# A change to a kernel

A Trainium2 kernel in Tile for eight cores. Each change is traced through the code before it is run; then its result is given, and at the end why.

## The inputs

From the reference program:

~~~python
D_MODEL = 1024
BATCH = 1
SEQ = 256
DEPTH = 2
HEAD_DIM = 64
N_HEADS_A = 8
N_KV_A = 2
HPG_A = N_HEADS_A // N_KV_A
N_HEADS_B = 8
N_HEADS = N_HEADS_A + N_HEADS_B
WIDTH_A = N_HEADS_A * HEAD_DIM
WIDTH_B = N_HEADS_B * HEAD_DIM
MIX_WIDTH = WIDTH_A + WIDTH_B
KV_A = N_KV_A * HEAD_DIM
IN_SPLITS = (WIDTH_A, KV_A, KV_A, KV_A, KV_A, KV_A, KV_A, N_HEADS_A * 3, WIDTH_B, WIDTH_B, WIDTH_B)
IN_WIDTH = sum(IN_SPLITS)
CMP_LEN = 32
CMP_STRIDE = 16
CMP_HIDDEN = 256
SEL_BLOCK = 64
SEL_TOPK = 16
WIN_A = 512
NSA_QBLOCK = 64
DIL_PAIRS = ((128, 1), (512, 4), (2048, 16))
N_BUCKETS = 32
MAX_DISTANCE = 2048
D_FF = 2816
N_EXPERTS = 8
TOP_K = 2
D_FF_EXPERT = 3584
MOE_CHUNK = 256
RMS_EPS = 1e-6
NEG = -1e30
SCALE = HEAD_DIM ** -0.5
kernel_name = 'hymba_nsa_dilated_moe_trunk'
_drawn_inputs = setup_float32
def setup_float32(seed: int = 0) -> dict:
    key = jax.random.key(0)
    k = jax.random.split(key, 24)
    n_dense = (DEPTH + 1) // 2
    n_moe = DEPTH // 2
    def nrm(kk, shape, scale):
        return jax.random.normal(kk, shape, jnp.float32) * scale
    def gain(kk, shape):
        return 1.0 + 0.02 * jax.random.normal(kk, shape, jnp.float32)
    return {
        'x': nrm(k[0], (BATCH, SEQ, D_MODEL), 1.0),
        'rel_bias': nrm(k[1], (N_BUCKETS, N_HEADS), 0.5),
        'attn_norm': gain(k[2], (DEPTH, D_MODEL)),
        'w_in': nrm(k[3], (DEPTH, D_MODEL, IN_WIDTH), D_MODEL ** -0.5),
        'nsa_q_norm': gain(k[4], (DEPTH, HEAD_DIM)),
        'nsa_k_norm': gain(k[5], (DEPTH, 3, HEAD_DIM)),
        'cmp_pos': nrm(k[6], (DEPTH, 2, CMP_LEN, HEAD_DIM), 0.1),
        'cmp_w1': nrm(k[7], (DEPTH, 2, CMP_LEN * HEAD_DIM, CMP_HIDDEN), (CMP_LEN * HEAD_DIM) ** -0.5),
        'cmp_b1': nrm(k[8], (DEPTH, 2, CMP_HIDDEN), 0.01),
        'cmp_w2': nrm(k[9], (DEPTH, 2, CMP_HIDDEN, HEAD_DIM), CMP_HIDDEN ** -0.5),
        'dil_q_norm': gain(k[10], (DEPTH, HEAD_DIM)),
        'dil_k_norm': gain(k[11], (DEPTH, HEAD_DIM)),
        'out_norm': gain(k[12], (DEPTH, MIX_WIDTH)),
        'w_out': nrm(k[13], (DEPTH, MIX_WIDTH, D_MODEL), MIX_WIDTH ** -0.5),
        'ffn_norm': gain(k[14], (DEPTH, D_MODEL)),
        'ffn_w_gate': nrm(k[15], (n_dense, D_MODEL, D_FF), D_MODEL ** -0.5),
        'ffn_w_up': nrm(k[16], (n_dense, D_MODEL, D_FF), D_MODEL ** -0.5),
        'ffn_w_down': nrm(k[17], (n_dense, D_FF, D_MODEL), D_FF ** -0.5),
        'router_w': nrm(k[18], (n_moe, D_MODEL, N_EXPERTS), D_MODEL ** -0.5),
        'exp_w_gate': nrm(k[19], (n_moe, N_EXPERTS, D_MODEL, D_FF_EXPERT), D_MODEL ** -0.5),
        'exp_w_up': nrm(k[20], (n_moe, N_EXPERTS, D_MODEL, D_FF_EXPERT), D_MODEL ** -0.5),
        'exp_w_down': nrm(k[21], (n_moe, N_EXPERTS, D_FF_EXPERT, D_MODEL), D_FF_EXPERT ** -0.5),
    }
def setup_float32(seed=0):
    import zlib
    import numpy as np
    out = dict(_drawn_inputs(seed))
    spreads = {}
    factors = {'nsa_k_norm': 3.559, 'cmp_b1': 3.361, 'dil_q_norm': 2.712, 'dil_k_norm': 3.335}
    for name, (base, spread) in spreads.items():
        noise = np.random.default_rng([zlib.crc32(name.encode()), seed]).standard_normal(out[name].shape)
        drawn = base * np.exp(spread * noise) if base else spread * noise
        out[name] = jnp.asarray(drawn.astype(out[name].dtype))
    for name, factor in factors.items():
        out[name] = (out[name] * factor).astype(out[name].dtype)
    return out
def setup_inputs():
    return {k: jnp.asarray(v).astype(jnp.bfloat16) for k, v in setup_float32(0).items()}
~~~

## The kernel

This version passes the check below. Parts that the changes do not touch are left out, as marked.

~~~python
import contextlib
import math
import ml_dtypes
import numpy as np
import concourse.bass as bass
from concourse import mybir
AX = ("core_a", "core_b", "hbm")
GROUPS = [list(range(8))]
L = 2
NS = 96
EPS = 1e-6
NEG = -1e30
SYNC = mybir.DependencyInfo(mybir.DependencyClass.Sync, mybir.DependencyReason.DATA)
C_ID, C_BD, C_TRI, C_IOTA, C_END = 0, 128, 256, 384, 672
OHR = 36
# ... lines 16 to 31 left out
def _consts():
# ... lines 33 to 38 left out
    o = np.zeros((OHR, 514), np.float32)
# ... lines 40 to 57 left out
def kernel(tc, ins, outs):
    nc = tc.nc
    bf, f32, hf = mybir.dt.bfloat16, mybir.dt.float32, mybir.dt.float16
    AF, ALU = mybir.ActivationFunctionType, mybir.AluOpType
    ET = mybir.EngineType
    X = mybir.AxisListType.X
    V, S, T, P = nc.vector, nc.scalar, nc.tensor, nc.gpsimd
    out = outs[0]
    pid = nc.sync.partition_id()
    grp = pid // 4
# ... lines 68 to 75 left out
    dp = es.enter_context(tc.tile_pool(name="dram", bufs=1, space=bass.MemoryType.DRAM))
    def mm(o, l, r, start=True, stop=True, **kw):
        T.matmul(o, l, r, start=start, stop=stop, **kw)
    stream = []
    DEPTH = 4
    def sdma(out_ap, in_ap, eng=None):
        ins_ = (eng or nc.sync).dma_start(out=out_ap, in_=in_ap)
        if len(stream) >= DEPTH:
            tc.add_manual_dep(ins_.ins, stream[-DEPTH].ins.name, SYNC, reason="pace")
        stream.append(ins_)
# ... lines 86 to 91 left out
    cst = cp.tile([128, C_END], bf, name="cst_sb")
    ident = cst[:, C_ID:C_ID + 128]
    bdiag = cst[:, C_BD:C_BD + 128]
# ... lines 95 to 97 left out
    idh = cp.tile([128, 128], hf, name="idh")
    idf = cp.tile([128, 128], f32, name="idf")
    onef = cp.tile([128, 128], f32, name="onef")
    ones = cp.tile([128, 128], bf, name="ones")
    wsrc = cp.tile([128, 512], bf, name="wsrc")
    eps_t = cp.tile([128, 1], f32, name="eps_t")
    zero_t = cp.tile([128, 1], f32, name="zero_t")
    one_t = cp.tile([128, 1], f32, name="one_t")
    h_own = cp.tile([128, 2, 128], f32, name="h_own")
    biasA = cp.tile([128, 2, 256], bf, name="biasA")
    biasB = cp.tile([128, 2, 2, 256], bf, name="biasB")
    maskC = cp.tile([128, 2, 15], f32, name="maskC")
    gt = cp.tile([128, 32], f32, name="gt")
    ga = cp.tile([128, 8], f32, name="ga")
    posT = cp.tile([128, L, 32], f32, name="posT")
    wout = [cp.tile([128, 8, 128], bf, name=f"wout{l}") for l in range(L)]
    rwo = cp.tile([128, 8], bf, name="rwo")
    sel = cp.tile([128, 16], f32, name="sel")
# ... lines 116 to 119 left out
    for j in range(7):
        exp_keys.append(("d", j))
    exp_t = {}
    def load_exp(pool, key):
        kind, j = key
        if kind == "d":
            t = pool.tile([128, 4, 1024], bf, name=f"we_{kind}{j}")
            src = ins["exp_w_down"][0, 0, j * 512:(j + 1) * 512, :].rearrange("(b p) d -> p b d", p=128)
            n = 1
        else:
            t = pool.tile([128, 8, 512], bf, name=f"we_{kind}{j}")
            w = ins["exp_w_gate"] if kind == "g" else ins["exp_w_up"]
            src = w[0, 0, :, j * 512:(j + 1) * 512].rearrange("(k p) f -> p k f", p=128)
            n = 2
        exp_t[key] = t
        for a in range(4):
            sdma(t[:, a * n:(a + 1) * n, :], src[:, a * n:(a + 1) * n, :])
    early = contextlib.ExitStack()
    ep = early.enter_context(tc.sbuf_pool(name="early", bufs=1))
    psp = early.enter_context(tc.psum_pool(name="ps", bufs=7))
    def bank(name, dt=f32):
        return psp.tile([128, 512 if dt == f32 else 1024], dt, name=name, tag="b")
    wps = [None]
    def warm(n):
        if wps[0] is None:
            wps[0] = psp.tile([128, 512], f32, name="wps", tag="w", bufs=1)
        for _ in range(n):
            mm(wps[0][:], ones[:], wsrc[:])
    O_KC, O_VC, O_QA, O_QB, O_KS, O_KB, O_KW, O_VS, O_VW, O_VB, O_G = 0, 64, 128, 192, 256, 320, 384, 448, 512, 576, 640
    def win_tile():
        return ep.tile([128, 8, 643], bf, name="win", tag="win")
    def win_piece(t, l, dst, col, n=64):
        sdma(t[:, :, dst:dst + n], ins["w_in"][l, :, bass.ds(col, n)].rearrange("(k p) c -> p k c", p=128))
# ... lines 153 to 164 stand in the diff
        win_piece(t, l, O_G, 1280 + pid * 3, 3)
    def load_w1(l):
        t = ep.tile([128, 32, 256], bf, name="w1", tag="w1")
        for q in range(4):
            for i in range(2):
                sdma(t[i * 64:(i + 1) * 64, q * 8:(q + 1) * 8, :],
                     ins["cmp_w1"][l, i, q * 512:(q + 1) * 512, :].rearrange("(l d) h -> d l h", d=64))
        t2 = ep.tile([128, 2, 2, 64], bf, name="w2", tag="w2", bufs=2)
        sdma(t2[:], ins["cmp_w2"][l].rearrange("i (h p) d -> p i h d", p=128))
        return t, t2
    def load_wout(l):
        for a in range(2):
            sdma(wout[l][a * 64:(a + 1) * 64, :, :], ins["w_out"][l, a * 512:a * 512 + 512, :].rearrange("(k p) c -> p k c", p=64))
    man = tc.manual_schedule(engines={ET.PE, ET.Activation, ET.DVE, ET.SP})
    man.__enter__()
    S.preload_act_table_set("natural_log_exp_and_others")
    V.memset(eps_t[:], EPS)
    V.memset(zero_t[:], 0.0)
    V.memset(one_t[:], 1.0)
    P.memset(ones[:], 1.0)
    P.memset(wsrc[:], 1.0)
    P.memset(onef[:], 1.0)
    rows = ep.tile([32, 128], bf, name="rows")
    V.memset(rows[:], 0.0)
    xt = ep.tile([128, 2, 1024], bf, name="xt", tag="rec")
    xo = ep.tile([128, 2, 128], bf, name="xo")
    tblc = ep.tile([OHR, 2], bf, name="tblc")
    oh = ep.tile([OHR, 514], bf, name="oh")
    posn = ep.tile([32, L, 2, 64], bf, name="posn")
# ... lines 194 to 208 stand in the diff
    P.dma_start(out=rows[R_QN:R_QN + 2, 0:64], in_=ins["nsa_q_norm"][:, :])
    P.dma_start(out=rows[R_QN:R_QN + 2, 64:128], in_=ins["dil_q_norm"][:, :])
    P.dma_start(out=rows[R_NK:R_NK + 6, 0:64], in_=ins["nsa_k_norm"].rearrange("l j d -> j l d"))
    P.dma_start(out=rows[R_NK + 2:R_NK + 4, 64:128], in_=ins["dil_k_norm"][:, :])
    P.dma_start(out=rows[R_B1:R_B1 + 8, :], in_=ins["cmp_b1"].rearrange("l i (h p) -> (l i h) p", p=128))
    P.dma_start(out=rows[R_FN:R_FN + 8, :], in_=ins["ffn_norm"][1].rearrange("(k p) -> k p", p=128))
    nc.sync.dma_start(out=rows[R_OA:R_OA + 2, :], in_=ins["attn_norm"][:, bass.ds(pid * 128, 128)])
# ... lines 216 to 223 stand in the diff
    load_wout(0)
    wgu = ep.tile([128, 2, 8, 352], bf, name="wgu")
    wdn = ep.tile([128, 3, 1024], bf, name="wdn")
    for i, nm in enumerate(("ffn_w_gate", "ffn_w_up")):
        src = ins[nm][0].rearrange("(k p) f -> p k f", p=128)
        for a in range(2):
            sdma(wgu[:, i, a * 4:a * 4 + 4, :], src[:, a * 4:a * 4 + 4, :])
    FB = ((0, 128), (128, 128), (256, 96))
    for b, (o, n) in enumerate(FB):
        sdma(wdn[0:n, b, :], ins["ffn_w_down"][0, o:o + n, :])
    NE0 = 3
    for key in exp_keys[:NE0]:
# ... lines 236 to 247 stand in the diff
    st0 = ep.tile([128, 2], f32, name="st0")
# ... lines 249 to 267 stand in the diff
            T.transpose(pt[:, 32 + l * 32:64 + l * 32], posn[:, l, :, :].rearrange("s i d -> s (i d)"), ident[0:32, 0:32])
# ... lines 269 to 294 stand in the diff
    def rowcast(rc):
        dg = ep.tile([128, 2, 128], f32, name="dg", tag="dg")
        V.tensor_tensor(dg[:], idf[:].unsqueeze(1).to_broadcast([128, 2, 128]),
                        rc[:].unsqueeze(2).to_broadcast([128, 2, 128]), ALU.mult)
        def emit():
            rbp = bank("rbp")
            mm(rbp[:, 0:256], onef[:], dg[:].rearrange("p i t -> p (i t)"))
            return rbp
        return emit
    def sumstats(xg, lo, n, name, pool=None):
        st = (pool or ep).tile([128, n], f32, name=name, tag=name)
        V.tensor_reduce(st[:], xg[:, :, lo:lo + 2 * n].bitcast(f32).rearrange("p r c -> p c r"), axis=X, op=ALU.add)
        return st
    def attention(l, hT, st, win, w1, w2):
        t = lambda shape, dt, name, **kw: ep.tile(shape, dt, name=name, tag="at_" + name, **kw)
        rc = t([128, 2], f32, "rc")
        rsqrt(rc[:], st[:], 1.0 / 1024, eps_t[:])
        rowc = rowcast(rc)
        ee = t([128, 2], f32, "ee")
        P.tensor_scalar(ee[:], st[:], 64 * EPS / 1024, 64 * EPS * EPS, ALU.mult, ALU.add)
        eed = t([128, 2, 128], bf, "eed")
        P.tensor_tensor(eed[:], ident.unsqueeze(1).to_broadcast([128, 2, 128]),
                        ee[:].unsqueeze(2).to_broadcast([128, 2, 128]), ALU.mult)
        eed2 = eed[:].rearrange("p i t -> p (i t)")
        def proj(p, rows_, c0, off):
            for k in range(8):
                mm(p[0:rows_, c0:c0 + 256], win[:, k, off:off + rows_], hT[:, k, 0:256], k == 0, k == 7)
        kv = bank("kv")
        proj(kv, 128, 0, O_KC)
        hps = []
        z = t([128, 4, 15], f32, "z")
# ... lines 326 to 332 stand in the diff
        kvs = t([128, 256], f32, "kvs")
# ... lines 334 to 341 stand in the diff
            for s_ in range(32):
                for i in range(2):
                    mm(hps[i][:, h * 16:h * 16 + 15], w1[i * 64:(i + 1) * 64, s_, h * 128:(h + 1) * 128], blk[i * 64:(i + 1) * 64, s_, :], s_ == 0, s_ == 31)
        def hidden_pre():
# ... lines 346 to 354 stand in the diff
            V.tensor_scalar_add(z2[:], z2[:], 1.0)
            V.reciprocal(z2[:], z2[:])
            V.tensor_tensor(hid[:], z[:], z2[:], ALU.mult)
        nat = [None]
        def natural(i):
            if i == 0:
                nat[0] = bank("nat")
            for k in range(8):
                mm(nat[0][:, i * 256:i * 256 + 195], hT[:, k, i * 128:(i + 1) * 128], win[:, k, O_VS:O_VS + 195], k == 0, k == 7)
        kcp = vcp = kcr = None
        kcs = t([64, 15], bf, "kcs")
        kcr = t([64, 15], f32, "kcr")
        kcn = t([64, 15], hf, "kcn")
        vcn = t([15, 64], hf, "vcn")
        def kvc_mm():
            kcp_, vcp_ = bank("kcp"), bank("vcp")
            for h in range(2):
                mm(kcp_[0:64, 0:15], w2[:, 0, h, :], hid[:, h, :], h == 0, h == 1)
            for h in range(2):
                mm(vcp_[0:15, 0:64], hid[:, 2 + h, :], w2[:, 1, h, :], h == 0, h == 1)
            S.activation(kcs[:], kcp_[0:64, 0:15], AF.Square)
            return kcp_, vcp_
        def kvc_norm():
            s4 = bank("s4")
            mm(s4[0:64, 0:15], bdiag[0:64, 0:64], kcs[:])
            rsqrt(kcr[:], s4[0:64, 0:15], 1.0 / 64, eps_t[0:64, :])
# ... lines 381 to 400 stand in the diff
        S.activation(sqw[:], kwp[0:64, 0:256], AF.Square)
# ... lines 402 to 445 stand in the diff
            for i in range(2):
                n = 128 * (i + 1)
                o = s[:, i * 256:i * 256 + n]
                if b < 2:
                    mm(o, ident, biasA[:, i, 0:n], True, False)
                else:
                    mm(o, ident, biasB[:, 0, i, 0:n], True, False)
# ... lines 453 to 491 stand in the diff
            ptp = bank(f"pt{b}", hf)
            T.transpose(ptp[:, 0:128], pr[b][:, 0, 0:128], idh[:])
            T.transpose(ptp[:, 128:256], pr[b][:, 1, 0:128], idh[:])
# ... lines 495 to 545 stand in the diff
        V.tensor_copy(om[:, 256:264].bitcast(f32), so[:, 0:4])
        oG = ep.tile([128, 8, 264], hf, name="oG", tag="oG")
        warm(8)
        exchange(oG[:].bitcast(f32), om[:].bitcast(f32), "repeat", "R p f -> S p R f")
        pA, pB = bank("pA"), bank("pB")
        for i in range(2):
            for k in range(8):
                mm(pA[:, i * 128:(i + 1) * 128], oG[0:64, k, i * 128:(i + 1) * 128], wout[l][0:64, k, :], k == 0, k == 7)
                mm(pB[:, i * 128:(i + 1) * 128], oG[64:128, k, i * 128:(i + 1) * 128], wout[l][64:128, k, :], k == 0, k == 7)
        ro = sumstats(oG, 256, 4, "ro")
        rsqrt(ro[:], ro[:], 1.0 / 512, eps_t[:])
        for u, pp in ((0, pA), (1, pB)):
            for i in range(2):
                V.scalar_tensor_tensor(h_own[:, i, :], pp[:, i * 128:(i + 1) * 128], ro[:, 2 * i + u:2 * i + u + 1], h_own[:, i, :], ALU.mult, ALU.add)
    def send_h(grow):
        hx = ep.tile([128, 260], hf, name="hx", tag="hx")
        jk = ep.tile([128, 128], bf, name="jk", tag="jk")
        pth = bank("pth")
        for i in range(2):
            T.transpose(pth[:, i * 128:(i + 1) * 128], h_own[:, i, :], idf[:])
# ... lines 566 to 572 stand in the diff
    hG = send_h(R_OF)
    stf = sumstats(hG, 256, 2, "stf")
    rsqrt(stf[:], stf[:], 1.0 / 1024, eps_t[:])
    S.preload_act_table_set("silu_and_others")
    rowc = rowcast(stf)
    gu = []
    for b, (o, n) in enumerate(FB):
        p = bank(f"gu{b}")
        for i in range(2):
            for k in range(8):
                mm(p[0:n, i * 256:(i + 1) * 256], wgu[:, i, k, o:o + n], hG[:, k, 0:256], k == 0, k == 7)
        if b == 0:
            rbp = rowc()
            rbf = ep.tile([128, 256], f32, name="rbf", tag="at_rb")
            V.tensor_copy(rbf[:], rbp[:, 0:256])
        gu.append(p)
    fhid = ep.tile([128, 3, 256], hf, name="fhid")
    for b, (o, n) in enumerate(FB):
        a1 = ep.tile([128, 256], f32, name="fa1", tag="fa1", bufs=2)
        V.tensor_tensor(a1[0:n, :], gu[b][0:n, 0:256], rbf[0:n, :], ALU.mult)
        S.activation(a1[0:n, :], a1[0:n, :], AF.Silu)
        V.tensor_tensor(fhid[0:n, b, :], a1[0:n, :], gu[b][0:n, 256:512], ALU.mult)
    S.preload_act_table_set("natural_log_exp_and_others")
    part = ep.tile([128, 8, 2, 128], hf, name="part", tag="sc4")
    dn = {}
    for b, (o, n) in enumerate(FB[:2]):
        for i in range(2):
            for h in range(2):
                if b == 0:
                    dn[i, h] = bank(f"dn{i}{h}")
                mm(dn[i, h][:], fhid[0:n, b, i * 128:(i + 1) * 128], wdn[0:n, b, h * 512:(h + 1) * 512], b == 0, False)
    for i in range(2):
        for h in range(2):
            p = dn[i, h]
            mm(p[:], fhid[0:96, 2, i * 128:(i + 1) * 128], wdn[0:96, 2, h * 512:(h + 1) * 512], False, True)
            dst, src = part[:, h * 4:h * 4 + 4, i, :], p[:].rearrange("p (j d) -> p j d", j=4)
            if h:
                V.tensor_scalar_mul(dst, src, stf[:, i:i + 1])
# ... lines 611 to 617 stand in the diff
        mm(pr_[:, 0:256], idh[:], rec[:, k, :], k == 0, k == 7)
    h2 = h_own[:].rearrange("p i d -> p (i d)")
    V.tensor_tensor(h2, h2, pr_[:, 0:256], ALU.add)
    hG = send_h(R_OA + 1)
    V.tensor_copy(sel[:], selb[:])
    st1 = sumstats(hG, 256, 2, "st1")
    attention(1, hG, st1, win1, *w1_1)
    NX = 256 + 4 + 32
    mx_ = cp.tile([128, NX], hf, name="mxp")
    jk = ep.tile([128, 128], bf, name="jk", tag="jk")
    hTo = ep.tile([128, 256], hf, name="hTo")
    pth = bank("pth")
    for i in range(2):
        T.transpose(pth[:, i * 128:(i + 1) * 128], h_own[:, i, :], idf[:])
        S.activation(jk[:], h_own[:, i, :], AF.Square, accum_out=mx_[:, 256 + 2 * i:258 + 2 * i].bitcast(f32))
    V.tensor_scalar_mul(hTo[:], pth[:, 0:256], gt[:, R_OF + 1:R_OF + 2])
    lgq = bank("lgq")
    for i in range(2):
        mm(lgq[:, i * 8:i * 8 + 8], hTo[:, i * 128:(i + 1) * 128], rwo[:])
    S.copy(mx_[:, 0:256], h2)
    V.tensor_copy(mx_[:, 260:292].bitcast(f32), lgq[:, 0:16])
    early.close()
    late = contextlib.ExitStack()
    lp = late.enter_context(tc.sbuf_pool(name="late", bufs=1, reuse_waits="tile"))
    psp = late.enter_context(tc.psum_pool(name="ps2", bufs=7))
    wps[0] = None
# ... lines 644 to 656 stand in the diff
    eq = lt([128, 2, 8], "eq")
    rank = lt([128, 2], "rank")
    den = lt([128, 2], "den")
# ... lines 660 to 689 stand in the diff
    V.tensor_copy(pos[:], psx[:, 0:2])
    cnt = lt([1, 1], "cnt", mybir.dt.int32)
    V.tensor_copy(cnt[:], psx[0:1, 2:3])
    def dispatch(base):
        Pm = lp.tile([128, 2, NS], hf, name="Pm", tag="Pm")
        for i in range(2):
            V.tensor_scalar(Pm[:, i, :], iota[:, base:base + NS], pos[:, i:i + 1], rm[:, i:i + 1], ALU.is_equal, ALU.mult)
        XT = lp.tile([128, 8, NS], hf, name="XT", tag="XT")
        for q in range(2):
            p = bank("xsel")
            for kk in range(4):
# ... lines 701 to 703 left out
            V.tensor_tensor(XT[:, q * 4:q * 4 + 4, :], p[:, 0:4 * NS].rearrange("p (k s) -> p k s", k=4),
                            gt[:, R_FN + q * 4:R_FN + 4 + q * 4].unsqueeze(2).to_broadcast([128, 4, NS]), ALU.mult)
# ... lines 706 to 708 left out
    def gates_v(base):
        Pg = lp.tile([128, 2, NS], hf, name="Pg", tag="Pm")
        for i in range(2):
            V.tensor_scalar(Pg[:, i, :], iota[:, base:base + NS], pos[:, i:i + 1], gate[:, i:i + 1], ALU.is_equal, ALU.mult)
        return Pg
    def gates_t(Pg):
        pgt = bank("pgt", hf)
        for i in range(2):
            T.transpose(pgt[0:NS, i * 128:(i + 1) * 128], Pg[:, i, :], idh[:])
        PgT = lp.tile([NS, 256], hf, name="PgT", tag="PgT")
        V.tensor_copy(PgT[:], pgt[0:NS, 0:256])
        return PgT
    def experts(XT, mid=None):
        hidm = lp.tile([128, 28, NS], hf, name="hidm", tag="hidm")
        r = None
        for j in range(7):
            for q in range(2):
                p = bank("egu")
# ... lines 727 to 734 left out
                V.tensor_tensor(hidm[:, bb:bb + 2, :], sg[:].rearrange("p (b s) -> p b s", b=2), p[:, 2 * NS:4 * NS].rearrange("p (b s) -> p b s", b=2), ALU.mult)
            if j in (0, 2) and mid is not None:
                r = mid(j, r)
        yT = lp.tile([128, 8, NS], hf, name="yT", tag="yT")
        yp = bank("ytr", hf)
        def back(d):
            T.transpose(yp[0:NS, d * 128:(d + 1) * 128], yT[:, d, :], idh[:])
        for d in range(8):
            p = bank("ydn")
            for b in range(28):
                mm(p[:, 0:NS], exp_t[("d", b // 4)][:, b % 4, d * 128:(d + 1) * 128], hidm[:, b, :], b == 0, b == 27)
            (S.copy if d % 2 else V.tensor_copy)(yT[:, d, :], p[:, 0:NS])
# ... lines 747 to 749 left out
        y = lp.tile([NS, 1024], hf, name="y", tag="y")
        S.copy(y[:, 0:512], yp[0:NS, 0:512])
        V.tensor_copy(y[:, 512:1024], yp[0:NS, 512:1024])
        return y, r
    def scatter(y, PgT, acc):
        for h in range(2):
            for i in range(2):
                p = bank("sct")
                mm(p[:], PgT[:, i * 128:(i + 1) * 128], y[:, h * 512:(h + 1) * 512])
                dst, src = part[:, h * 4:h * 4 + 4, i, :], p[:].rearrange("p (j d) -> p j d", j=4)
                if acc:
                    V.tensor_tensor(dst, dst, src, ALU.add)
                else:
                    (S.copy if i else V.tensor_copy)(dst, src)
    def mid(j, r):
        if j == 2:
            return gates_t(r)
        V.tensor_scalar_add(den[:], den[:], 1.0)
        V.reciprocal(den[:], den[:])
        V.tensor_tensor(gate[:], gate[:], den[:], ALU.mult)
        V.tensor_tensor(gate[:], gate[:], msk[:], ALU.mult)
# ... lines 771 to 776 stand in the diff
    n_own = nc.values_load(cnt[0:1, 0:1], min_val=0, max_val=256)
    def overflow(base):
        XTo = dispatch(base)
        PgTo = gates(base)
        yo, _ = experts(XTo)
        scatter(yo, PgTo, True)
    with tc.If(n_own > NS, preferred_fallthrough_block=False):
        overflow(NS)
# ... lines 785 to 791 stand in the diff
        mm(pr_[:, 0:256], idh[:], rec[:, k, :], k == 0, k == 7)
    ob = lp.tile([128, 256], bf, name="ob")
    V.tensor_tensor(ob[:], h2, pr_[:, 0:256], ALU.add)
    fin = lp.tile([128, 2, 8, 128], bf, name="fin")
    exchange(fin[:], ob[:].rearrange("p (i d) -> p i d", i=2), "repeat", "R p i f -> S p i R f")
    nc.sync.dma_start(out=out[0].rearrange("(i p) d -> p i d", p=128), in_=fin[:].rearrange("p i r d -> p i (r d)"))
    man.__exit__(None, None, None)
    late.close()
    es.close()
~~~

## The check

Each version is built for the chip and then run in the instruction-level simulator with its race detector on. The run must end, and the outputs must be finite and agree with the reference within bounds. A version can fail by a data race, a semaphore race, a deadlock, NaN or inf, wrong values, a read of memory that it has not written, or a refusal by the build. The simulator fills memory that was never written with NaN and refuses most reads of bytes that still belong to an earlier tile. Tile gives a tile its slot at its first write; tiles of one tag take their slots in the order in which the code first writes them, while other ready work may be reordered; a deadlock over slots is found when the kernel is built.

## Change 1, to the kernel above

~~~diff
--- before.py
+++ after.py
@@ -153,12 +153,13 @@
     def win_kv(t, l):
         win_piece(t, l, O_KC, 512 + grp * 64)
         win_piece(t, l, O_VC, 640 + grp * 64)
-    def win_rest(t, l):
+    def win_qk(t, l):
         win_piece(t, l, O_QA, pid * 64)
         win_piece(t, l, O_QB, 1304 + pid * 64)
         win_piece(t, l, O_KS, 768 + grp * 64)
         win_piece(t, l, O_KB, 1816 + pid * 64)
         win_piece(t, l, O_KW, 1024 + grp * 64)
+    def win_v(t, l):
         win_piece(t, l, O_VS, 896 + grp * 64)
         win_piece(t, l, O_VW, 1152 + grp * 64)
         win_piece(t, l, O_VB, 2328 + pid * 64)
@@ -194,15 +195,14 @@
     selb = ep.tile([128, 16], bf, name="selb")
     rowa = ep.tile([8, 128], bf, name="rowa")
     S.dma_start(out=cst[:, 0:128], in_=d_const[:, 0:128])
-    for i in range(2):
-        S.dma_start(out=xt[:, i, :], in_=ins["x"][0, i * 128:(i + 1) * 128, :])
-        if i == 0:
-            S.dma_start(out=rowa[:], in_=ins["attn_norm"][0].rearrange("(k p) -> k p", p=128))
+    S.dma_start(out=xt[:, 0, :], in_=ins["x"][0, 0:128, :])
+    S.dma_start(out=rowa[:], in_=ins["attn_norm"][0].rearrange("(k p) -> k p", p=128))
+    S.dma_start(out=xt[:, 1, :], in_=ins["x"][0, 128:256, :])
     S.dma_start(out=cst[:, 128:C_END], in_=d_const[:, 128:C_END])
     win0 = win_tile()
     R_FN, R_ON, R_OA, R_OF, R_QN, R_NK, R_B1 = 0, 8, 10, 12, 14, 16, 22
+    nc.sync.dma_start(out=tblc[0:32, :], in_=ins["rel_bias"].rearrange("b (t h) -> b t h", t=2)[:, :, bass.ds(pid, 1)].rearrange("b t h -> b (t h)"))
     win_kv(win0, 0)
-    nc.sync.dma_start(out=tblc[0:32, :], in_=ins["rel_bias"].rearrange("b (t h) -> b t h", t=2)[:, :, bass.ds(pid, 1)].rearrange("b t h -> b (t h)"))
     P.dma_start(out=oh[:], in_=d_oh[:, :])
     P.dma_start(out=tblc[32:OHR, :], in_=d_oh[32:OHR, 512:514])
     P.dma_start(out=posn[:], in_=ins["cmp_pos"].rearrange("l i s d -> s l i d"))
@@ -216,8 +216,9 @@
     nc.sync.dma_start(out=rows[R_OF:R_OF + 2, :], in_=ins["ffn_norm"][:, bass.ds(pid * 128, 128)])
     nc.sync.dma_start(out=rows[R_ON:R_ON + 2, 0:64], in_=ins["out_norm"][:, bass.ds(pid * 64, 64)])
     nc.sync.dma_start(out=rows[R_ON:R_ON + 2, 64:128], in_=ins["out_norm"][:, bass.ds(512 + pid * 64, 64)])
+    win_qk(win0, 0)
     w1_0 = load_w1(0)
-    win_rest(win0, 0)
+    win_v(win0, 0)
     nc.sync.dma_start(out=xo[:], in_=ins["x"][0, :, bass.ds(pid * 128, 128)].rearrange("(i p) d -> p i d", p=128))
     nc.sync.dma_start(out=rwo[:], in_=ins["router_w"][0, bass.ds(pid * 128, 128), :])
     nc.sync.dma_start(out=selb[:], in_=d_sel[:, :][bass.ds(pid, 1), :].to_broadcast([128, 16]))
@@ -236,12 +237,13 @@
         load_exp(expw, key)
     win1 = win_tile()
     win_kv(win1, 1)
-    win_rest(win1, 1)
+    win_qk(win1, 1)
+    win_v(win1, 1)
     w1_1 = load_w1(1)
     load_wout(1)
     for key in exp_keys[NE0:NE]:
         load_exp(expw, key)
-    warm(7)
+    warm(13)
     pt = bank("rowaT", bf)
     T.transpose(pt[:, 0:8], rowa[:], ident[0:8, 0:8])
     V.tensor_copy(ga[:], pt[:, 0:8])
@@ -249,19 +251,39 @@
     junk = ep.tile([128, 1024], bf, name="junk", tag="hG")
     hT0 = ep.tile([128, 8, 256], hf, name="hT0", tag="sc4")
     for i in range(2):
-        p = bank("xT", bf)
-        for k in range(8):
-            T.transpose(p[:, k * 128:(k + 1) * 128], xt[:, i, k * 128:(k + 1) * 128], ident)
+        pa_, pb_ = bank("xTa", bf), bank("xTb", bf)
+        for k in range(5):
+            T.transpose(pa_[:, k * 128:(k + 1) * 128], xt[:, i, k * 128:(k + 1) * 128], ident)
+        for k in range(5, 8):
+            T.transpose(pb_[:, k * 128:(k + 1) * 128], xt[:, i, k * 128:(k + 1) * 128], ident)
+        V.tensor_tensor(hT0[:, 0:5, i * 128:(i + 1) * 128], pa_[:].rearrange("p (k t) -> p k t", k=8)[:, 0:5, :],
+                        ga[:, 0:5].unsqueeze(2).to_broadcast([128, 5, 128]), ALU.mult)
         S.activation(junk[:], xt[:, i, :], AF.Square, accum_out=st0[:, i:i + 1])
-        pv_ = p[:].rearrange("p (k t) -> p k t", k=8)
-        V.tensor_tensor(hT0[:, 0:5, i * 128:(i + 1) * 128], pv_[:, 0:5, :], ga[:, 0:5].unsqueeze(2).to_broadcast([128, 5, 128]), ALU.mult)
         for k in range(5, 8):
-            S.activation(hT0[:, k, i * 128:(i + 1) * 128], pv_[:, k, :], AF.Copy, scale=ga[:, k:k + 1])
+            S.activation(hT0[:, k, i * 128:(i + 1) * 128], pb_[:, k * 128:(k + 1) * 128], AF.Copy, scale=ga[:, k:k + 1])
     V.tensor_copy(idh[:], ident)
     V.tensor_copy(idf[:], ident)
+    tb = ep.tile([OHR, 2, 128], bf, name="tb")
+    V.tensor_copy(tb[:], tblc[:].unsqueeze(2).to_broadcast([OHR, 2, 128]))
+    wab = ep.tile([128, 3, 512], bf, name="wab")
+    pa = bank("pa")
+    mm(pa[:], tb[:, 0, :], oh[:, 0:512])
+    pb = bank("pb")
+    mm(pb[:], tb[:, 1, :], oh[:, 0:512])
+    V.tensor_copy(wab[:, 1, :], pb[:])
+    S.copy(wab[:, 0, :], pa[:])
+    V.tensor_tensor(wab[:, 2, :], pb[:], wab[:, 1, :], ALU.subtract)
+    skd = []
+    for j in (1, 0, 2):
+        d = dp.tile([66048], bf, name=f"skew{j}")
+        nc.gpsimd.dma_start(out=d[0:65536].rearrange("(p k) -> p k", k=512), in_=wab[:, j, :])
+        skd.append(d)
+    for j, d in zip((1, 0, 2), skd):
+        for i in range(2):
+            off = 255 - 128 * i
+            src = d[off:off + 511 * 128].rearrange("(p k) -> p k", k=511)[:, 0:256]
+            nc.gpsimd.dma_start(out=biasA[:, i, :] if j == 0 else biasB[:, j - 1, i, :], in_=src)
     def prologue2():
-        tb = ep.tile([OHR, 2, 128], bf, name="tb")
-        V.tensor_copy(tb[:], tblc[:].unsqueeze(2).to_broadcast([OHR, 2, 128]))
         pt = bank("rowsT", bf)
         T.transpose(pt[:, 0:32], rows[:], ident[0:32, 0:32])
         for l in range(L):
@@ -269,26 +291,6 @@
         V.tensor_copy(gt[:], pt[:, 0:32])
         V.tensor_scalar_mul(gt[:, R_QN:R_QN + 2], gt[:, R_QN:R_QN + 2], 0.125)
         V.tensor_copy(posT[:], pt[:, 32:96].rearrange("p (l s) -> p l s", l=L))
-        wab = ep.tile([128, 3, 512], bf, name="wab")
-        pa = bank("pa")
-        mm(pa[:], tb[:, 0, :], oh[:, 0:512])
-        pb = bank("pb")
-        mm(pb[:], tb[:, 1, :], oh[:, 0:512])
-        S.copy(wab[:, 0, :], pa[:])
-        S.copy(wab[:, 1, :], pb[:])
-        def rest():
-            V.tensor_tensor(wab[:, 2, :], pb[:], wab[:, 1, :], ALU.subtract)
-            skd = []
-            for j in range(3):
-                d = dp.tile([66048], bf, name=f"skew{j}")
-                nc.gpsimd.dma_start(out=d[0:65536].rearrange("(p k) -> p k", k=512), in_=wab[:, j, :])
-                skd.append(d)
-            for j in range(3):
-                for i in range(2):
-                    off = 255 - 128 * i
-                    src = skd[j][off:off + 511 * 128].rearrange("(p k) -> p k", k=511)[:, 0:256]
-                    nc.gpsimd.dma_start(out=biasA[:, i, :] if j == 0 else biasB[:, j - 1, i, :], in_=src)
-        return rest
     def rsqrt(dst, src, scale, bias_t):
         S.activation(dst, src, AF.Ln, bias=bias_t, scale=scale)
         S.activation(dst, dst, AF.Exp, bias=zero_t[0:dst.shape[0], :], scale=-0.5)
@@ -326,7 +328,8 @@
         z2 = t([128, 4, 15], f32, "z2")
         hid = t([128, 4, 15], hf, "hid")
         blk = t([128, 32, 15], hf, "blk")
-        rest = prologue2() if l == 0 else None
+        if l == 0:
+            prologue2()
         rbp = rowc()
         rb = t([128, 256], f32, "rb")
         S.copy(rb[:], rbp[:, 0:256])
@@ -334,8 +337,6 @@
         V.tensor_tensor(kvs[:], kv[:, 0:256], rb[:], ALU.mult)
         src = bass.AP(kvs[:].tensor, kvs[:].offset, [list(kvs[:].ap[0]), [1, 32], [16, 15]])
         V.tensor_tensor(blk[:], src, posT[:, l, :].unsqueeze(2).to_broadcast([128, 32, 15]), ALU.add)
-        if rest is not None:
-            rest()
         def compress_mm(h):
             if h == 0:
                 hps.extend([bank("hpk"), bank("hpv")])
@@ -346,9 +347,9 @@
             for i in range(2):
                 V.tensor_tensor(z[:, 2 * i:2 * i + 2, :], hps[i][:, 0:32].rearrange("p (c n) -> p c n", c=2)[:, :, 0:15],
                                 gt[:, R_B1 + 4 * l + 2 * i:R_B1 + 4 * l + 2 * i + 2].unsqueeze(2).to_broadcast([128, 2, 15]), ALU.add)
-            P.tensor_tensor(z2[:], z[:], z[:], ALU.mult)
-            P.tensor_scalar(z2[:], z2[:], 0.044715, 1.0, ALU.mult, ALU.add)
-            P.tensor_tensor(z2[:], z2[:], z[:], ALU.mult)
+            V.tensor_tensor(z2[:], z[:], z[:], ALU.mult)
+            V.tensor_scalar(z2[:], z2[:], 0.044715, 1.0, ALU.mult, ALU.add)
+            V.tensor_tensor(z2[:], z2[:], z[:], ALU.mult)
         def hidden_exp():
             S.activation(z2[:], z2[:], AF.Exp, scale=-2.0 * math.sqrt(2.0 / math.pi))
         def hidden_post():
@@ -381,20 +382,13 @@
         def kvc_fin():
             V.scalar_tensor_tensor(kcn[:], kcp[0:64, 0:15], gt[0:64, R_NK + l:R_NK + 1 + l], kcr[:], ALU.mult, ALU.mult)
             V.tensor_copy(vcn[:], vcp[0:15, 0:64])
-        if l == 0:
-            warm(8)
-            compress_mm(0)
-            warm(2)
-            compress_mm(1)
-            warm(4)
-            hidden_pre()
-            hidden_exp()
-            hidden_post()
-        qk = bank("qk")
-        sq = t([128, 512], bf, "sqqk")
+        sq = t([128, 2, 256], bf, "sqqk")
+        qk = []
         for b in range(2):
-            proj(qk, 128, b * 256, O_QA + 128 * b)
-            S.activation(sq[:, b * 256:(b + 1) * 256], qk[:, b * 256:(b + 1) * 256], AF.Square)
+            p = bank(f"qk{b}")
+            proj(p, 128, 0, O_QA + 128 * b)
+            S.activation(sq[:, b, :], p[:, 0:256], AF.Square)
+            qk.append(p)
         kwp = bank("kwp")
         proj(kwp, 64, 0, O_KW)
         sqw = t([64, 256], bf, "sqw")
@@ -402,44 +396,47 @@
         s2 = bank("s2")
         for b in range(2):
             mm(s2[:, b * 256:(b + 1) * 256], ones[:], eed2, True, False)
-            mm(s2[:, b * 256:(b + 1) * 256], bdiag, sq[:, b * 256:(b + 1) * 256], False, True)
+            mm(s2[:, b * 256:(b + 1) * 256], bdiag, sq[:, b, :], False, True)
         nrm = t([128, 2, 256], f32, "nrm")
         rsqrt(nrm[:].rearrange("p b t -> p (b t)"), s2[:], 1.0 / 64, zero_t[:])
         if l == 1:
             compress_mm(0)
+            compress_mm(1)
+            hidden_pre()
         s3 = bank("s3")
         mm(s3[0:64, 0:256], ones[:, 0:64], eed2, True, False)
         mm(s3[0:64, 0:256], bdiag[0:64, 0:64], sqw[:], False, True)
         nrw = t([64, 256], f32, "nrw")
-        rsqrt(nrw[:], s3[0:64, 0:256], 1.0 / 64, zero_t[0:64, :])
-        natural(0)
+        S.activation(nrw[:], s3[0:64, 0:256], AF.Ln, bias=zero_t[0:64, :], scale=1.0 / 64)
         if l == 1:
-            compress_mm(1)
+            hidden_exp()
+        S.activation(nrw[:], nrw[:], AF.Exp, bias=zero_t[0:64, :], scale=-0.5)
+        if l == 1:
+            natural(0)
+            natural(1)
         else:
-            kcp, vcp = kvc_mm()
-            kvc_norm()
-        natural(1)
-        nat = nat[0]
+            warm(10)
         qn = t([128, 2, 256], hf, "qn")
         kwn = t([64, 256], hf, "kwn")
         for b in range(2):
             gi = (R_QN, R_NK + 2)[b] + l
-            V.scalar_tensor_tensor(qn[:, b, :], qk[:, b * 256:(b + 1) * 256], gt[:, gi:gi + 1], nrm[:, b, :], ALU.mult, ALU.mult)
+            V.scalar_tensor_tensor(qn[:, b, :], qk[b][:, 0:256], gt[:, gi:gi + 1], nrm[:, b, :], ALU.mult, ALU.mult)
+        if l == 1:
+            hidden_post()
         V.scalar_tensor_tensor(kwn[:], kwp[0:64, 0:256], gt[0:64, R_NK + 4 + l:R_NK + 5 + l], nrw[:], ALU.mult, ALU.mult)
         vn = t([128, 2, 192], hf, "vn")
         gl = t([128, 2, 3], f32, "gl")
-        for i in range(2):
-            S.activation(vn[:, i, :], nat[:, i * 256:i * 256 + 192], AF.Copy, scale=rc[:, i:i + 1])
-        if l == 0:
-            kvc_fin()
-            P.tensor_copy(h_own[:], xo[:])
-        else:
-            hidden_pre()
-        for i in range(2):
-            V.tensor_scalar_mul(gl[:, i, :], nat[:, i * 256 + 192:i * 256 + 195], rc[:, i:i + 1])
-        S.activation(gl[:], gl[:], AF.Exp, scale=-1.0)
+        def values():
+            for i in range(2):
+                V.tensor_scalar_mul(gl[:, i, :], nat[0][:, i * 256 + 192:i * 256 + 195], rc[:, i:i + 1])
+            for i in range(2):
+                S.activation(vn[:, i, :], nat[0][:, i * 256:i * 256 + 192], AF.Copy, scale=rc[:, i:i + 1])
+            S.activation(gl[:], gl[:], AF.Exp, scale=-1.0)
+        def gates_fin():
+            V.tensor_scalar_add(gl[:], gl[:], 1.0)
+            V.reciprocal(gl[:], gl[:])
         sc = {}
-        for b in (2, 0, 1):
+        def scores(b):
             s = bank(f"sc{b}")
             q = qn[0:64, 0, :] if b < 2 else qn[64:128, 0, :]
             kk = (qn[0:64, 1, :], kwn[:], qn[64:128, 1, :])[b]
@@ -453,39 +450,44 @@
                     mm(o, ident, biasB[:, 1, i, 0:n], False, False)
                 mm(o, q[:, i * 128:(i + 1) * 128], kk[:, 0:n], False, True)
             sc[b] = s
-        if l == 0:
-            V.tensor_scalar(maskC[:], biasA[:, :, 31:256:16], -1e29, None, ALU.is_gt)
-        mx = [[t([128, 1], f32, f"mx{b}{i}") for i in range(2)] for b in range(4)]
-        sm = [t([128, 2], f32, f"sm{b}") for b in range(4)]
-        pr = [t([128, 2, 256], hf, f"pr{b}") for b in range(3)] + [t([128, 2, 15], hf, "pr3")]
         def scmm():
             s = bank("scc")
             for i in range(2):
                 o = s[:, i * 16:i * 16 + 15]
                 mm(o, ident, biasA[:, i, 31:256:16], True, False)
                 mm(o, qn[0:64, 0, i * 128:(i + 1) * 128], kcn[:], False, True)
-            return s
+            sc[3] = s
+        mx = [t([128, 2], f32, f"mx{b}") for b in range(4)]
+        sm = [t([128, 2], f32, f"sm{b}") for b in range(4)]
+        pr = [t([128, 2, 256], hf, f"pr{b}") for b in range(3)] + [t([128, 2, 15], hf, "pr3")]
+        def part_of(b, i):
+            n = 128 * (i + 1) if b < 3 else 15
+            w_ = 256 if b < 3 else 16
+            return sc[b][:, i * w_:i * w_ + n], pr[b][:, i, 0:n]
         def smax(b):
             for i in range(2):
-                n = 128 * (i + 1) if b < 3 else 15
-                s = sc[b][:, i * 256:i * 256 + n] if b < 3 else scc[:, i * 16:i * 16 + 15]
-                V.tensor_reduce(mx[b][i][:], s, axis=X, op=ALU.max, negate=True)
-                S.activation(pr[b][:, i, 0:n], s, AF.Exp, bias=mx[b][i][:], scale=1.0, accum_out=sm[b][:, i:i + 1])
+                V.tensor_reduce(mx[b][:, i:i + 1], part_of(b, i)[0], axis=X, op=ALU.max, negate=True)
+        def sexp(b):
+            for i in range(2):
+                s, p_ = part_of(b, i)
+                S.activation(p_, s, AF.Exp, bias=mx[b][:, i:i + 1], scale=1.0, accum_out=sm[b][:, i:i + 1])
         def swt(b):
             V.reciprocal(sm[b][:], sm[b][:])
             if b == 3:
                 V.tensor_tensor(sm[b][:], sm[b][:], gl[:, :, 0], ALU.mult)
             for i in range(2):
-                n = 128 * (i + 1) if b < 3 else 15
-                p_ = pr[b][:, i, 0:n]
+                p_ = part_of(b, i)[1]
                 if b == 2:
                     V.tensor_scalar_mul(p_, p_, sm[b][:, i:i + 1])
                 elif b < 2:
                     V.tensor_scalar(p_, p_, sm[b][:, i:i + 1], gl[:, i, b + 1:b + 2], ALU.mult, ALU.mult)
                 else:
                     V.scalar_tensor_tensor(p_, p_, sm[b][:, i:i + 1], maskC[:, i, :], ALU.mult, ALU.mult)
-        oT = bank("oT")
+        oT = None
         def pv(b, ev):
+            nonlocal oT
+            if oT is None:
+                oT = bank("oT")
             r0 = 64 if b == 2 else 0
             vs = {0: 0, 1: 64, 2: 128}[b]
             o = oT[r0:r0 + 64, :]
@@ -495,51 +497,92 @@
             T.transpose(ptp[:, 256:384], pr[b][:, 1, 128:256], idh[:])
             pts = t([128, 384], hf, f"pts{b}")
             ev(pts[:], ptp[:, 0:384])
-            st_ = b in (2, 0)
-            mm(o[:, 0:256], vn[:, 0, vs:vs + 64], pts[:, 0:256], st_, False)
-            mm(o[:, 128:256], vn[:, 1, vs:vs + 64], pts[:, 256:384], False, b != 0)
-        smax(2)
-        if l == 1:
+            def fin():
+                mm(o[:, 0:256], vn[:, 0, vs:vs + 64], pts[:, 0:256], b in (2, 0), False)
+                mm(o[:, 128:256], vn[:, 1, vs:vs + 64], pts[:, 256:384], False, b == 2)
+            return fin
+        def pv3():
+            ptp = bank("pt3", hf)
+            for i in range(2):
+                T.transpose(ptp[0:15, i * 128:(i + 1) * 128], pr[3][:, i, :], idh[:])
+            pts3 = t([15, 256], hf, "pts3")
+            S.copy(pts3[:], ptp[0:15, 0:256])
+            return lambda: mm(oT[0:64, 0:256], vcn[:], pts3[:], False, True)
+        if l == 0:
+            V.tensor_scalar(maskC[:], biasA[:, :, 31:256:16], -1e29, None, ALU.is_gt)
+            scores(2)
+            smax(2)
+            sexp(2)
+            scores(0)
+            smax(0)
+            sexp(0)
+            scores(1)
+            smax(1)
+            sexp(1)
+            swt(2)
+            warm(6)
+            compress_mm(0)
+            compress_mm(1)
+            warm(6)
+            hidden_pre()
             hidden_exp()
+            hidden_post()
+            P.tensor_copy(h_own[:], xo[:])
+            kcp, vcp = kvc_mm()
+            kvc_norm()
+            kvc_fin()
+            natural(0)
+            natural(1)
+            values()
+            gates_fin()
+            f2 = pv(2, V.tensor_copy)
+            swt(0)
+            scmm()
+            f0 = pv(0, V.tensor_copy)
+            smax(3)
+            sexp(3)
+            swt(1)
+            f2()
+            f0()
+            f1 = pv(1, V.tensor_copy)
+            swt(3)
+            f3 = pv3()
+            f1()
+            f3()
+        else:
+            scores(2)
+            values()
+            smax(2)
+            sexp(2)
+            scores(0)
+            kcp, vcp = kvc_mm()
             smax(0)
-            hidden_post()
-            kcp, vcp = kvc_mm()
+            scores(1)
+            sexp(0)
+            kvc_norm()
             swt(2)
-            kvc_norm()
             smax(1)
             kvc_fin()
-            warm(1)
-            pv(2, V.tensor_copy)
-            V.tensor_scalar_add(gl[:], gl[:], 1.0)
-            V.reciprocal(gl[:], gl[:])
-            scc = scmm()
+            sexp(1)
+            scmm()
+            f2 = pv(2, S.copy)
+            gates_fin()
             swt(0)
             smax(3)
-        else:
-            scc = scmm()
-            smax(0)
-            V.tensor_scalar_add(gl[:], gl[:], 1.0)
-            V.reciprocal(gl[:], gl[:])
-            swt(2)
-            smax(1)
-            warm(2)
-            pv(2, V.tensor_copy)
-            swt(0)
-            smax(3)
-        pv(0, S.copy)
-        swt(3)
-        ptp = bank("pt3", hf)
-        for i in range(2):
-            T.transpose(ptp[0:15, i * 128:(i + 1) * 128], pr[3][:, i, :], idh[:])
-        pts3 = t([15, 256], hf, "pts3")
-        S.copy(pts3[:], ptp[0:15, 0:256])
-        swt(1)
-        mm(oT[0:64, 0:256], vcn[:], pts3[:], False, False)
-        pv(1, V.tensor_copy)
+            sexp(3)
+            f0 = pv(0, V.tensor_copy)
+            f2()
+            swt(1)
+            f0()
+            swt(3)
+            f1 = pv(1, S.copy)
+            f3 = pv3()
+            f1()
+            f3()
         om = t([128, 264], hf, "om")
         osq = t([128, 256], bf, "osq")
         S.activation(osq[:], oT[:, 0:256], AF.Square)
-        V.tensor_scalar_mul(om[:, 0:256], oT[:, 0:256], gt[:, R_ON + l:R_ON + l + 1])
+        S.activation(om[:, 0:256], oT[:, 0:256], AF.Copy, scale=gt[:, R_ON + l:R_ON + l + 1])
         so = bank("so")
         for i in range(2):
             mm(so[:, 2 * i:2 * i + 2], osq[:, i * 128:(i + 1) * 128], bsel)
@@ -566,7 +609,7 @@
             S.activation(jk[:], h_own[:, i, :], AF.Square, accum_out=hx[:, 256 + 2 * i:258 + 2 * i].bitcast(f32))
         V.tensor_scalar_mul(hx[:, 0:256], pth[:, 0:256], gt[:, grow:grow + 1])
         hG = ep.tile([128, 8, 260], hf, name="hG", tag="hG")
-        warm(9)
+        warm(12)
         exchange(hG[:].bitcast(f32), hx[:].bitcast(f32), "repeat", "R p f -> S p R f")
         return hG
     attention(0, hT0, st0, win0, *w1_0)
@@ -611,7 +654,7 @@
             else:
                 S.activation(dst, src, AF.Copy, scale=stf[:, i:i + 1])
     rec = ep.tile([128, 8, 256], hf, name="rec", tag="rec")
-    warm(9)
+    warm(12)
     exchange(rec[:], part[:].rearrange("p s i d -> p s (i d)"), "rearrange", "R p S f -> S p R f")
     pr_ = bank("rsum")
     for k in range(8):
@@ -644,13 +687,12 @@
     for key in exp_keys[NE:]:
         load_exp(lp, key)
     hN = lp.tile([128, 8, NX], hf, name="hN", tag="hN")
-    warm(14)
+    warm(17)
     exchange(hN[:].bitcast(f32), mx_[:].bitcast(f32), "repeat", "R p f -> S p R f")
     lt = lambda shape, name, dt=f32: lp.tile(shape, dt, name=name)
     sl = sumstats(hN, 256, 18, "sl", lp)
     rc = lt([128, 2], "rcm")
     rsqrt(rc[:], sl[:, 0:2], 1.0 / 1024, eps_t[:])
-    lg = lt([128, 2, 8], "lg")
     m8 = lt([128, 2, 8], "m8")
     own = lt([128, 2, 8], "own")
     ow = lt([128, 2], "ow")
@@ -660,30 +702,23 @@
     gate = lt([128, 2], "gate")
     msk = lt([128, 2], "msk")
     mskb = lt([128, 2], "mskb", bf)
-    for i in range(2):
-        V.tensor_scalar_mul(lg[:, i, :], sl[:, 2 + 8 * i:10 + 8 * i], rc[:, i:i + 1])
-    V.tensor_tensor(own[:], lg[:], sel[:, 0:8].unsqueeze(1).to_broadcast([128, 2, 8]), ALU.mult)
+    lg = sl[:, 2:18].rearrange("p (i e) -> p i e", i=2)
+    V.tensor_tensor(own[:], lg, sel[:, 0:8].unsqueeze(1).to_broadcast([128, 2, 8]), ALU.mult)
     V.tensor_reduce(ow[:], own[:], axis=X, op=ALU.add)
     for i in range(2):
         V.scalar_tensor_tensor(eq[:, i, :], lg[:, i, :], ow[:, i:i + 1], sel[:, 8:16], ALU.is_equal, ALU.mult)
+    for i in range(2):
         V.scalar_tensor_tensor(eq[:, i, :], lg[:, i, :], ow[:, i:i + 1], eq[:, i, :], ALU.is_gt, ALU.add)
     V.tensor_reduce(rank[:], eq[:], axis=X, op=ALU.add)
-    V.tensor_scalar(msk[:], rank[:], 2.0, None, ALU.is_lt)
-    V.tensor_copy(mskb[:], msk[:])
+    V.tensor_scalar(mskb[:], rank[:], 2.0, None, ALU.is_lt)
     psx = bank("psx")
     mm(psx[:, 0:1], tri, mskb[:, 0:1], True, True)
     mm(psx[:, 1:2], tri, mskb[:, 1:2], True, False)
     mm(psx[:, 1:2], ones[:], mskb[:, 0:1], False, True)
     mm(psx[:, 2:3], ones[:], mskb[:, 0:1], True, False)
     mm(psx[:, 2:3], ones[:], mskb[:, 1:2], False, True)
-    warm(5)
-    for i in range(2):
-        V.max(m8[:, i, :], lg[:, i, :])
-    V.tensor_tensor(den[:], m8[:, :, 1], m8[:, :, 0], ALU.subtract)
-    V.tensor_tensor(gate[:], ow[:], m8[:, :, 0], ALU.subtract)
-    S.activation(den[:], den[:], AF.Exp)
-    S.activation(gate[:], gate[:], AF.Exp)
-    S.preload_act_table_set("silu_and_others")
+    warm(2)
+    V.tensor_copy(msk[:], mskb[:])
     rm = lt([128, 2], "rm")
     V.tensor_tensor(rm[:], rc[:], msk[:], ALU.mult)
     pos = lt([128, 2], "pos")
@@ -771,6 +806,15 @@
         return gates_v(0)
     part = lp.tile([128, 8, 2, 128], hf, name="partm")
     XT = dispatch(0)
+    for i in range(2):
+        V.max(m8[:, i, :], lg[:, i, :])
+    V.tensor_tensor(den[:], m8[:, :, 1], m8[:, :, 0], ALU.subtract)
+    V.tensor_tensor(gate[:], ow[:], m8[:, :, 0], ALU.subtract)
+    V.tensor_tensor(den[:], den[:], rc[:], ALU.mult)
+    V.tensor_tensor(gate[:], gate[:], rc[:], ALU.mult)
+    S.activation(den[:], den[:], AF.Exp)
+    S.activation(gate[:], gate[:], AF.Exp)
+    S.preload_act_table_set("silu_and_others")
     y, PgT = experts(XT, mid)
     scatter(y, PgT, False)
     warm(3)
@@ -785,7 +829,7 @@
         with tc.If(n_own > 2 * NS, preferred_fallthrough_block=False):
             overflow(2 * NS)
     rec = lp.tile([128, 8, 256], hf, name="recm", tag="hN")
-    warm(6)
+    warm(7)
     exchange(rec[:], part[:].rearrange("p s i d -> p s (i d)"), "rearrange", "R p S f -> S p R f")
     pr_ = bank("rsum")
     for k in range(8):
~~~

### Trace

1. Hunks in order.
- `win_rest` splits into `win_qk` and `win_v`.
- The x loads are unrolled, and the `tblc` load moves ahead of `win_kv`.
- `win_qk(win0, 0)` moves before `load_w1(0)`. `win1` gets both halves.
- The x transposes use two banks, `xTa` and `xTb`, per half.
- The bias prologue (`tb`, `wab`, `skew`, `biasA`, `biasB`) leaves `prologue2`/`rest` for straight code.
- The GELU polynomial moves from Pool to DVE. `qk` becomes two banks, and `sq` becomes 3-D.
- The attention body is reordered through `values`, `gates_fin`, `scores`, `smax`/`sexp`, `pv` returning `fin`, and `pv3`. `oT` is made lazily, and `om` is written by ScalarE.
- `warm` counts change.
- The router uses unscaled `lg` as a view of `sl`, `mskb` is written directly, and the gate exponentials move after `dispatch(0)`.

2. Window loads. `O_QA..O_KW` come from `win_qk`. `O_VS`, `O_VW`, `O_VB` and the unchanged `O_G` line fall into `win_v`. Both run for both layers, so `natural`'s columns 448 to 642 are all written.

Tag "win" in `ep` (bufs=1) has one slot. Could win1's load block SP while layer 0 still needs something from SP? Layer 0's last reader of `win0` is now `natural(1)`, after compress. The loads it needs (`w1_0`, `win_v(win0, 0)`, `xo`) are all issued before `win_kv(win1, 1)`. The bias loads use the gpsimd queue. `w1_1` comes after win1 on SP, and compress comes before `natural` on PE. The chain runs one way.

3. x transposes. `pa_` gets columns 0:640 (k=0..4) and is read through `[:, 0:5, :]`. `pb_` gets 640:1024 and is read at k=5..7. No unwritten column is read. DVE reads one bank and ScalarE the other. Each pair of 2-byte transpose outputs fills aligned words, 128 wide. Banks so far: rowaT, two xTa, two xTb, then `pa` and `pb`, seven in all, and the earlier ones are released by reads already issued.

4. Bias prologue. `tb` reads `tblc` rows 0:32 (SP) and 32:36 (Pool DMA), both issued earlier. `wab[:, 1]` is the bf16 copy of `pb` and is written before `V.tensor_tensor(wab[:, 2, :], pb[:], wab[:, 1, :], ...)`, which has one PSUM input as allowed.

With order (1, 0, 2), j=0 goes to `biasA` and j=1, 2 to `biasB[:, 0]` and `biasB[:, 1]`. Does the zip mispair? `skd` is appended in the same (1, 0, 2) order, so each d matches its j. For i=0 the last element read is 255+127*511+255 = 65407, below the 65536 written. These are tracked tiles, so Tile orders the DRAM write before the read.

5. `prologue2` still writes `gt` and `posT` before `blk` and `hidden_pre` use them. No name `rest` remains in the printed lines.

6. PSUM slots, layer 0. Kv, rowsT and rbp end at `kvs`. Then qk0, qk1, kwp, s2 and s3 make five, freed by `nrm`, `nrw`, `qn` and `kwn`. Next come sc2, sc0 and sc1, each read by `smax` and `sexp` at once. Then hpk and hpv (freed by `hidden_pre`), kcp, vcp and s4, nat, pt2, scc, pt0, oT, pt1 and pt3. The count never reaches seven with a pending later reader.

`oT = bank("oT")` is called inside `pv(2)`, but its first write is `f2()`, after pt0's. That is only an order of first writes.

7. PSUM slots, layer 1. After `compress_mm(1)`, qk0, qk1, kwp, s2, hpk and hpv are live, and s3 is the seventh. `nat` is the eighth: does it wait on something behind itself? s2's last reader (Ln for `nrm`) and hpk/hpv's reader (`hidden_pre`) both precede `natural(0)` in the code and do not depend on it. So no cycle forms. Later, sc0, kcp, vcp, sc1 and s4 coexist: five, plus sc2 until `sexp(2)`, already issued.

8. Accumulation in `oT`. `first_mm` clears bits for the bank and the quadrants written (the Trainium skill, PSUM page). `f2` writes rows 64:128, `f0` starts rows 0:64, and `f1` and `f3` add without start. Both layers run f2, f0, f1, f3. `f2` cannot be cleared by `f0`, whose quadrants differ. The only stop on rows 0:64 is in `f3`, the last. In scc and hpk/hpv each group ends before the next start in its bank. The changed s2 reads use the same ranges.

9. Read-before-write in the reordered body.
- Layer 0: `gates_fin` precedes `swt(0)`, `swt(1)` and `swt(3)`; `swt(2)` needs no `gl`. `values` precedes `f2`. `kvc_fin` precedes `scmm` and `pv3`. Each `swt(b)` precedes `pv(b)`.
- Layer 1: `hidden_pre` then `hidden_exp` precede `hidden_post`, which precedes `kvc_mm`. `kvc_fin` precedes `scmm`, `gates_fin` precedes `swt(0)`, and `swt(3)` precedes `pv3`.
- `kvc_norm` and `kvc_fin` see `kcp` and `vcp` as closure variables assigned by either branch.
- `part_of(3, i)` gives `sc[3][:, i*16:i*16+15]`, as `scmm` wrote it.
- Transposes read pr row 0 columns 0:128 and row 1 columns 0:256, exactly what `sexp` writes.
- `h_own` is copied from `xo` on Pool before its use after the exchange, a tracked dependency.

10. Operands. `om` is a ScalarE Copy from PSUM with an fp32 `[128,1]` scale. It writes columns 0:256, apart from the 256:264 that DVE writes. The GELU operands are SBUF tiles starting in quadrant 0. `values` has DVE and ScalarE reading one nat bank, and Tile serialises same-bank accesses of two engines.

11. Router. `sl` holds sums of squares in 0:2 and logits in 2:18, so the `lg` view has the right shape. `rc` is positive, so comparisons on unscaled logits keep the rank. `ow` is a one-hot sum, exactly the own logit, so the `is_equal` and tie mask hold. `mskb` is 0 or 1, exact in bf16, and `msk` is copied from it before `rm`.

`den` and `gate` are multiplied by `rc` before Exp, which restores the scale. Are they needed earlier? The printed part of `dispatch` uses `pos` and `rm`. `gate` is first used in `mid(0)`, after these lines. The silu preload still follows both Exps and precedes `experts`. Lines 701 to 703 and 706 to 708 are left out, so nothing is claimed about them.

12. Space: `lg` goes, eight `mx` tiles become four, and `tb` and `wab` keep their shapes. Growth is nil. Extra `warm` calls write only the unread `wps` bank.

13. Weighing. No fault emerged. The riskiest access is `nat` taking a slot in layer 1 with seven earlier banks around it, closed by s2's Ln and `hidden_pre` standing ahead of `natural(0)`. Next is the shared `win` slot, closed by every layer 0 load preceding win1 on SP. The version should pass.

Verdict before the run: it passes the check (chance of passing: 87 in 100).

### Result

The version passed the check.

## Why change 1 passed

A near version read memory that it had not written, or went out of bounds:

~~~text
concourse.bass_interp.WorkerFailure: Worker process crashed during simulation: 1 (exit code 1), 2 (exit code 1), 3 (exit code 1), 4 (exit code 1), 5 (exit code 1), 6 (exit code 1), 7 (exit code 1), 8 (exit code 1)
Worker 1 raised RuntimeError: Attempt to read data for sbuf tensor z2_1015 (id: 123) accessed memory that's potentially conflicting with
- z2_387 (line 311, id: 65)
(The other workers' errors are in this exception's `raised`, and on stderr.)
~~~

From that version to this one:

~~~diff
--- before.py
+++ after.py
@@ -403,4 +403,5 @@
             compress_mm(0)
             compress_mm(1)
+            hidden_pre()
         s3 = bank("s3")
         mm(s3[0:64, 0:256], ones[:, 0:64], eed2, True, False)
@@ -418,6 +419,4 @@
         qn = t([128, 2, 256], hf, "qn")
         kwn = t([64, 256], hf, "kwn")
-        if l == 1:
-            hidden_pre()
         for b in range(2):
             gi = (R_QN, R_NK + 2)[b] + l
~~~

The place where the near version broke is layer 1's in-place `S.activation(z2[:], z2[:], AF.Exp, scale=...)` in `hidden_exp`, now called between the Ln and the Exp of `nrw`. Its input is written only by `hidden_pre`, through `V.tensor_tensor(z2[:], z[:], z[:], ALU.mult)` and the two instructions after it. Here `hidden_pre()` stands directly after `compress_mm(1)`, ahead of `s3` and so ahead of `hidden_exp()`. Tile records the write and then the read, and orders ScalarE behind DVE.

In the near version `hidden_pre()` stood after the `kwn` tile was made, behind `hidden_exp()`. The first access to layer 1's `z2` was then a read. `t` gives the tile the tag `at_z2` in a pool with `bufs=1`, so layer 0's `z2` has the same slot. The message names exactly that pair, `z2_1015` against `z2_387`. It names no instruction, but in the near version `hidden_exp` is the only access to layer 1's `z2` ahead of `hidden_pre`.

The deciding rule comes from the check as stated and from the message: a tile gets its slot at its first write, and most reads of bytes still belonging to an earlier tile, this one included, are refused. Had the read gone through, `hidden_pre` would have overwritten the exponential afterwards (not run).

On a chip. No chip run of this version is shown, and a pass in the simulator leaves that open.

The trace in hindsight. The forecast was right. Step 9 decided it with "`hidden_pre` then `hidden_exp` precede `hidden_post`", though it quoted no line for that order.

Step 9, "`kvc_norm` and `kvc_fin` see `kcp` and `vcp`": `kvc_norm` uses `kcs`, `s4` and `kcr`; of the two helpers only `kvc_fin` reads those banks. Step 13, "every layer 0 load preceding win1 on SP": `xt` is loaded on the ScalarE queue and `posn`, `oh` and the biases on gpsimd; only the SP loads listed in step 2 are meant.

Recounted and right: 65407 in step 4, seven banks in step 3, `nat` as eighth request in step 7. The pass settles the slot doubts of steps 2, 6 and 7 for the build and simulator. Step 11 left the unseen `dispatch` lines open.

To carry over. When helper calls are moved within a reordered body, check for each layer that the call writing a reused-tag tile comes before every call that reads it, in-place updates included.
